# A change to a kernel

A Trainium2 kernel in Tile. Each change is traced through the code before it is run; then its result is given, and at the end why.

## The inputs

From the reference program:

~~~python
D_MODEL = 1024
BATCH = 1
SEQ = 1024
DEPTH = 2
CHUNK = 64
N_MIXERS = 2
FOX_HEADS = 8
FOX_HEAD_DIM = D_MODEL // FOX_HEADS
Q_BLOCK = 128
RET_HEADS = 4
RET_QK_DIM = D_MODEL // RET_HEADS
RET_V_DIM = 2 * D_MODEL // RET_HEADS
D_FF = -(-8 * D_MODEL // (3 * 256)) * 256
ROPE_BASE = 10000.0
EPS = 1e-6
N_FOX_LAYERS = (DEPTH + 1) // 2
N_RET_LAYERS = DEPTH // 2
kernel_name = "fox_retnet_interleaved_trunk"
_drawn_inputs = setup_inputs
def setup_inputs(seed: int = 0) -> dict:
    key = jax.random.key(seed)
    ks = jax.random.split(key, 12)
    f32 = jnp.float32
    x = jax.random.normal(ks[0], (BATCH, SEQ, D_MODEL), f32)
    norm_mix = 1.0 + 0.02 * jax.random.normal(ks[1], (DEPTH, D_MODEL), f32)
    norm_ffn = 1.0 + 0.02 * jax.random.normal(ks[2], (DEPTH, D_MODEL), f32)
    fox_w_in = jax.random.normal(ks[3], (N_FOX_LAYERS, D_MODEL, 3 * D_MODEL + FOX_HEADS), f32) * D_MODEL ** -0.5
    fox_b_f = 3.0 + 0.5 * jax.random.normal(ks[4], (N_FOX_LAYERS, FOX_HEADS), f32)
    fox_w_out = jax.random.normal(ks[5], (N_FOX_LAYERS, D_MODEL, D_MODEL), f32) * D_MODEL ** -0.5
    ret_w_in = jax.random.normal(ks[6], (N_RET_LAYERS, D_MODEL, 6 * D_MODEL), f32) * D_MODEL ** -0.5
    ret_w_out = jax.random.normal(ks[7], (N_RET_LAYERS, 2 * D_MODEL, D_MODEL), f32) * (2 * D_MODEL) ** -0.5
    ffn_w_in = jax.random.normal(ks[8], (DEPTH, D_MODEL, 2 * D_FF), f32) * D_MODEL ** -0.5
    ffn_w_out = jax.random.normal(ks[9], (DEPTH, D_FF, D_MODEL), f32) * D_FF ** -0.5
    final_norm = 1.0 + 0.02 * jax.random.normal(ks[10], (D_MODEL,), f32)
    return {"x": x, "norm_mix": norm_mix, "norm_ffn": norm_ffn,
            "fox_w_in": fox_w_in, "fox_b_f": fox_b_f, "fox_w_out": fox_w_out,
            "ret_w_in": ret_w_in, "ret_w_out": ret_w_out,
            "ffn_w_in": ffn_w_in, "ffn_w_out": ffn_w_out, "final_norm": final_norm}
def setup_inputs(seed=0):
    import zlib
    import numpy as np
    out = dict(_drawn_inputs(seed))
    spreads = {}
    factors = {}
    for name, (base, spread) in spreads.items():
        noise = np.random.default_rng([zlib.crc32(name.encode()), seed]).standard_normal(out[name].shape)
        drawn = base * np.exp(spread * noise) if base else spread * noise
        out[name] = __import__('jax').numpy.asarray(drawn.astype(out[name].dtype))
    for name, factor in factors.items():
        out[name] = (out[name] * factor).astype(out[name].dtype)
    return out
~~~

## The kernel

This version passes the check below. Parts that the changes do not touch are left out, as marked.

~~~python
from contextlib import ExitStack
import numpy as np
import concourse.bass as bass
import concourse.bass_isa as bass_isa
import concourse.tile as tile
from concourse import mybir
from concourse._compat import with_exitstack
F32 = mybir.dt.float32
F32R = mybir.dt.float32r
AF = mybir.ActivationFunctionType
ALU = mybir.AluOpType
PSUM = bass.MemoryType.PSUM
DRAM = bass.MemoryType.DRAM
P = 128
S = 1024
D = 1024
KT = D // P
H = 512
TB = S // P
EPS = 1e-6
FOX_HEADS = 8
RET_HEADS = 4
DFF = 2816
FT = DFF // P
CHUNK = 64
VF0 = 256 + FOX_HEADS
@with_exitstack
def trunk(ctx, tc, nc, d, out):
    cp = ctx.enter_context(tc.tile_pool(name="cp", bufs=1))
    yp = ctx.enter_context(tc.tile_pool(name="yp", bufs=16))
    dp = ctx.enter_context(tc.tile_pool(name="dp", bufs=1, space=DRAM))
    def const(name, shape):
        t = cp.tile(shape, F32, tag=name, name=name)
        nc.sync.dma_start(t, d[name])
        return t
    ones = cp.tile([P, P], F32, tag="ones", name="ones")
    nc.gpsimd.memset(ones, 1.0)
    zero = cp.tile([P, P], F32, tag="zero", name="zero")
    nc.scalar.activation(zero, ones, AF.Copy, scale=0.0)
    gains = cp.tile([P, 5, KT], F32, tag="gains", name="gains")
    nc.scalar.dma_start(gains, d["gains"])
    R = cp.tile([P, S], F32, tag="R", name="R")
    cnt = [0]
    def nm(s):
        cnt[0] += 1
        return f"{s}_{cnt[0]}"
    def small(shape, tag, bufs=2):
        return cp.tile(shape, F32, tag=tag, name=nm(tag), bufs=bufs)
    def wload(src, width=512):
        st = wp.tile([P, 512 + 16], F32, tag="st", name=nm("st"), bufs=2)[:, :width]
        nc.sync.dma_start(st, src)
        hi = wp.tile([P, 512 + 16], F32R, tag="wh", name=nm("wh"))[:, :width]
        lo = wp.tile([P, 512 + 16], F32R, tag="wl", name=nm("wl"))[:, :width]
        nc.scalar.copy(hi, st)
        nc.vector.tensor_tensor(lo, st, hi.bitcast(F32), op=ALU.subtract)
        return hi, lo
    def wtile(src, nk):
        parts = []
        for k in range(0, nk, 4):
            n = min(4, nk - k)
            hi, lo = wload(src[:, k * P:(k + n) * P], n * P)
            parts += [(hi[:, j * P:(j + 1) * P], lo[:, j * P:(j + 1) * P]) for j in range(n)]
        return parts
    def split(hi, lo, src):
        nc.scalar.copy(hi, src)
        nc.vector.tensor_tensor(lo, src, hi.bitcast(F32), op=ALU.subtract)
    def xtile():
        return (ap_.tile([P, S], F32R, tag="xh", name=nm("xh")),
                ap_.tile([P, S], F32R, tag="xl", name=nm("xl")))
    def mm3(ps, wts, acts, cols, first=True, last=True):
        n = len(wts)
        for k in range(n):
            wh, wl = wts[k]
            xh, xl = acts[k]
            nc.tensor.matmul(ps, wh, xh[:, cols], start=(first and k == 0), stop=False)
            nc.tensor.matmul(ps, wh, xl[:, cols], start=False, stop=False)
            nc.tensor.matmul(ps, wl, xh[:, cols], start=False, stop=(last and k == n - 1))
    HALF = (slice(0, H), slice(H, S))
    class Norm:
        def __init__(self, gi, pool, tag, acc_tag, bufs=2):
            self.gi, self.pool, self.tag, self.bufs = gi, pool, tag, bufs
            self.acc = [pool.tile([P, H], F32, tag=acc_tag, name=nm("acc"), bufs=2) for _ in range(2)]
            self.xg = []
            self.n = [0, 0]
        def feed(self, kt, halves, hi_lo=True):
            if hi_lo:
                g = gains[:, self.gi, kt:kt + 1]
                hi, lo = xtile()
                for h in range(2):
                    nc.scalar.activation(hi[:, HALF[h]], halves[h], AF.Copy, scale=g)
                    nc.vector.scalar_tensor_tensor(lo[:, HALF[h]], halves[h], g, hi[:, HALF[h]].bitcast(F32),
                                                   op0=ALU.mult, op1=ALU.subtract)
                self.xg.append((hi, lo))
        def square(self, h, src):
            if self.n[h] == 0:
                nc.scalar.activation(self.acc[h], src, AF.Square)
            else:
                q = self.pool.tile([P, H], F32, tag=self.tag, name=nm("sq"), bufs=self.bufs)
                nc.scalar.activation(q, src, AF.Square)
                nc.vector.tensor_tensor(self.acc[h], self.acc[h], q, op=ALU.add)
            self.n[h] += 1
    def rsqrt(v, n, r2=None):
        sd = small([P, n], "rs_a")
        nc.scalar.activation(sd, v, AF.Sqrt)
        r = small([P, n], "rs_b")
        nc.vector.reciprocal(r, sd)
        t = small([P, n], "rs_c")
        nc.vector.tensor_tensor(t, r, r, op=ALU.mult)
        nc.vector.tensor_tensor(t, t, v, op=ALU.mult)
        nc.vector.tensor_scalar(t, t, -0.5, 1.5, op0=ALU.mult, op1=ALU.add)
        if r2 is None:
            r2 = small([P, n], "rs_d")
        nc.vector.tensor_tensor(r2, r, t, op=ALU.mult)
        return r2
    def colsum(acc, mp, mtag):
        ps = mp.tile([P, H], F32, tag=mtag, name=nm("cs"))
        for b in range(4):
            nc.tensor.matmul(ps[:, b:b + 1], acc[:, b * P:(b + 1) * P], ones[:, 0:1], start=True, stop=True)
        return ps
    def rows(col, mp, mtag):
        ps = mp.tile([P, H], F32, tag=mtag, name=nm("rw"))
        for b in range(4):
            nc.tensor.matmul(ps[:, b * P:(b + 1) * P], col[:, b:b + 1].to_broadcast([P, P]), ident,
                             start=True, stop=True)
        return ps
    def rms(norm, mp, mtag, halves=(0, 1)):
        rc = small([P, TB], "rcol", 2)
        for h in halves:
            ps = colsum(norm.acc[h], mp, mtag)
            v = small([P, 4], "rv")
            nc.vector.tensor_scalar(v, ps[:, 0:4], 1.0 / D, EPS, op0=ALU.mult, op1=ALU.add)
            rsqrt(v, 4, rc[:, 4 * h:4 * h + 4])
        for h in halves:
            ps = rows(rc[:, 4 * h:4 * h + 4], mp, mtag)
            nc.scalar.copy(R[:, HALF[h]], ps)
        return rc
    xd = [dp.tile([P, S], F32, tag=f"xd{k}", name=f"xd{k}") for k in range(KT)]
    xd2 = [dp.tile([P, S], F32, tag=f"xe{k}", name=f"xe{k}") for k in range(KT)]
    with ExitStack() as fs:
        fp = fs.enter_context(tc.tile_pool(name="fox", bufs=2, reuse_waits="tile"))
        ap_ = fs.enter_context(tc.tile_pool(name="xg", bufs=KT, reuse_waits="tile"))
        wp = fs.enter_context(tc.tile_pool(name="wp", bufs=5, reuse_waits="tile"))
        mp = fs.enter_context(tc.tile_pool(name="foxp", bufs=1, space=PSUM, reuse_waits="tile"))
        od = [[dp.tile([P, S], F32, tag=f"od{h}{s}", name=f"od{h}{s}") for s in "hl"] for h in range(FOX_HEADS)]
        def mm_ps():
            return mp.tile([P, H], F32, tag="mm", name=nm("mm"), bufs=3)
        def half(tag, bufs=2):
            if tag in ("t", "x"):
                return yp.tile([P, H], F32, tag="y", name=nm(tag))
            return fp.tile([P, H], F32, tag=tag, name=nm(tag), bufs={"rec": 1, "o": 1}.get(tag, bufs))
        norm = Norm(0, fp, "acc", "mx")
        wk0 = None
        x0 = []
        for kt in range(KT):
            xs = []
            for h in range(2):
                t = half("t", 9)
                nc.sync.dma_start(t, d["xT"][:, kt, HALF[h]])
                xs.append(t)
            norm.feed(kt, xs)
            x0.append(xs)
            if kt == 0:
                wk0 = wtile(d["fox_qk"][1], KT)
        xg = norm.xg
        def proj_head(idx, evac):
            w = wk0 if idx == 1 else wtile(d["fox_qk"][idx], KT)
            for h in range(2):
                ps = mm_ps()
                mm3(ps, w, xg, HALF[h])
                evac(h, ps)
        def k_head(h):
            kh = fp.tile([P, S], F32R, tag="kh", name=nm("kh"))
            kl = fp.tile([P, S], F32R, tag="kl", name=nm("kl"))
            proj_head(2 * h + 1, lambda b, ps: split(kh[:, HALF[b]], kl[:, HALF[b]], ps))
            return kh, kl
        def q_head(h):
            qh = fp.tile([P, S], F32R, tag="qh", name=nm("qh"))
            ql = fp.tile([P, S], F32R, tag="ql", name=nm("ql"))
            def evac(b, ps):
                t = half("qf")
                nc.vector.tensor_tensor(t, ps, R[:, HALF[b]], op=ALU.mult)
                split(qh[:, HALF[b]], ql[:, HALF[b]], t)
            proj_head(2 * h, evac)
            return qh, ql
        def v_pair(p, rc):
            ws = []
            wid = VF0 if p == 0 else 256
            src = d["fox_v0"] if p == 0 else d["fox_v"][p - 1]
            for k in range(0, KT, 2):
                hi, lo = wload(src[:, k * wid:(k + 2) * wid], 2 * wid)
                ws += [(hi[:, j * wid:(j + 1) * wid], lo[:, j * wid:(j + 1) * wid]) for j in range(2)]
            vs = []
            z = small([P, TB, FOX_HEADS], "fz", 1) if p == 0 else None
            for b in range(TB):
                ps = mm_ps()
                tk = slice(b * P, (b + 1) * P)
                for k in range(KT):
                    xh, xl = xg[k]
                    wh, wl = ws[k]
                    nc.tensor.matmul(ps[:, :wid], xh[:, tk], wh, start=(k == 0), stop=False)
                    nc.tensor.matmul(ps[:, :wid], xh[:, tk], wl, start=False, stop=False)
                    nc.tensor.matmul(ps[:, :wid], xl[:, tk], wh, start=False, stop=(k == KT - 1))
                vh = fp.tile([P, 256], F32R, tag="vh", name=nm("vh"), bufs=12)
                vl = fp.tile([P, 256], F32R, tag="vl", name=nm("vl"), bufs=12)
                r = rc[:, b:b + 1]
                nc.scalar.activation(vh, ps[:, :256], AF.Copy, scale=r)
                nc.vector.scalar_tensor_tensor(vl, ps[:, :256], r, vh.bitcast(F32), op0=ALU.mult, op1=ALU.subtract)
                if p == 0:
                    nc.vector.scalar_tensor_tensor(z[:, b, :], ps[:, 256:VF0], r, bf, op0=ALU.mult, op1=ALU.add)
                vs.append((vh, vl))
            return vs, z
        def decay_bias(z):
            n = TB * FOX_HEADS
            zz = z.rearrange("p b h -> p (b h)")
            m = small([P, n], "f_m", 1)
            sg = small([P, n], "f_sg", 1)
            s = small([P, n], "f_s", 1)
            s2 = small([P, n], "f_s2", 1)
            a = small([P, n], "f_a", 1)
            nc.vector.tensor_scalar(m, zz, -1.0, None, op0=ALU.mult)
            nc.vector.tensor_tensor(m, m, zz, op=ALU.min)
# ... lines 222 to 233 left out
            nc.vector.tensor_scalar(m, zz, 0.0, None, op0=ALU.min)
            lf = small([P, n], "f_lf", 1)
            nc.vector.scalar_tensor_tensor(lf, a, -2.0, m, op0=ALU.mult, op1=ALU.add)
            ps = mp.tile([P, H], F32, tag="ms", name=nm("c"))
            nc.tensor.matmul(ps[:, 0:n], tri, lf, start=True, stop=True)
            nc.tensor.matmul(ps[:, n:2 * n], ones, lf, start=True, stop=True)
            pre = small([P, TB + 1, FOX_HEADS], "f_pre", 1)
            nc.vector.memset(pre[:, 0, :], 0.0)
            for b in range(TB):
                nc.vector.tensor_tensor(pre[:, b + 1, :], pre[:, b, :],
                                        ps[:, n + b * FOX_HEADS:n + (b + 1) * FOX_HEADS], op=ALU.add)
            c = small([P, TB, FOX_HEADS], "f_c", 1)
            nc.vector.tensor_tensor(c, ps[:, 0:n].rearrange("p (b h) -> p b h", b=TB), pre[:, 0:TB, :], op=ALU.add)
            dk = []
            for qh in range(2):
                t = small([P, TB, FOX_HEADS], f"f_d{qh}", 1)
                for b in range(TB):
                    nc.vector.tensor_tensor(t[:, b, :], pre[:, 4 * qh + 2, :], c[:, b, :], op=ALU.subtract)
                dk.append(t)
            return dk
        last_o = []
        def attend(h, kk, qq, vs, dk, rks):
            kh, kl = kk
            qh_, ql_ = qq
            vc = slice((h % 2) * P, (h % 2 + 1) * P)
            for qb in range(2):
                nkb = 4 * qb + 4
                ts = []
                mx = half("mx")
                for kb in range(nkb):
                    dg = kb - 4 * qb
                    c0 = max(0, min(dg, 2)) * P
                    ps = mp.tile([P, H], F32, tag="st", name=nm("st"), bufs=2)
                    ks = slice(kb * P, (kb + 1) * P)
                    qs = slice(qb * H + c0, (qb + 1) * H)
                    nc.tensor.matmul(ps[:, c0:], kh[:, ks], qh_[:, qs], start=True, stop=False)
                    nc.tensor.matmul(ps[:, c0:], kh[:, ks], ql_[:, qs], start=False, stop=False)
                    nc.tensor.matmul(ps[:, c0:], kl[:, ks], qh_[:, qs], start=False, stop=True)
                    t = half("t", 9)
                    nc.scalar.activation(t[:, c0:], ps[:, c0:], AF.Identity, scale=rks[:, kb:kb + 1],
                                         bias=dk[qb][:, kb, h:h + 1])
                    if dg >= 0:
                        w = (dg + 1) * P - c0
                        nc.gpsimd.affine_select(t[:, c0:c0 + w], t[:, c0:c0 + w], pattern=[[1, w]],
                                                compare_op=ALU.is_ge, fill=-1e30, base=c0 - dg * P,
                                                channel_multiplier=-1)
                    if kb == 0:
                        if qb == 0:
                            nc.gpsimd.tensor_copy(mx, t)
                    elif kb == 1 and qb == 1:
                        nc.vector.tensor_tensor(mx, ts[0][0], t, op=ALU.max)
                    else:
                        nc.vector.tensor_tensor(mx[:, c0:], mx[:, c0:], t[:, c0:], op=ALU.max)
                    ts.append((t, c0))
                M = half("M")
                nc.gpsimd.partition_all_reduce(M, mx, channels=P, reduce_op=bass_isa.ReduceOp.max)
                pv = mp.tile([P, H], F32, tag="pv", name=nm("pv"), bufs=2)
                acc = half("acc")
                for kb, (t, c0) in enumerate(ts):
                    nc.vector.tensor_tensor(t[:, c0:], t[:, c0:], M[:, c0:], op=ALU.subtract)
                    nc.scalar.activation(t[:, c0:], t[:, c0:], AF.Exp)
                    ph = fp.tile([P, H], F32R, tag="ph", name=nm("ph"), bufs=3)
                    pl = fp.tile([P, H], F32R, tag="pl", name=nm("pl"), bufs=3)
                    split(ph[:, c0:], pl[:, c0:], t[:, c0:])
                    vh, vl = vs[kb]
                    nc.tensor.matmul(pv[:, c0:], vh[:, vc], ph[:, c0:], start=(kb == 0), stop=False)
                    nc.tensor.matmul(pv[:, c0:], vh[:, vc], pl[:, c0:], start=False, stop=False)
                    nc.tensor.matmul(pv[:, c0:], vl[:, vc], ph[:, c0:], start=False, stop=(kb == nkb - 1))
                    if kb == 0:
                        if qb == 0:
                            nc.gpsimd.tensor_copy(acc, t)
                    elif kb == 1 and qb == 1:
                        nc.vector.tensor_tensor(acc, ts[0][0], t, op=ALU.add)
                    else:
                        nc.vector.tensor_tensor(acc[:, c0:], acc[:, c0:], t[:, c0:], op=ALU.add)
                sm = half("M")
                nc.gpsimd.partition_all_reduce(sm, acc, channels=P, reduce_op=bass_isa.ReduceOp.add)
                rec = half("rec")
                nc.scalar.activation(rec, sm, AF.Ln)
                nc.scalar.activation(rec, rec, AF.Exp, scale=-1.0)
                nc.vector.tensor_tensor(sm, sm, rec, op=ALU.mult)
                nc.vector.scalar_tensor_tensor(rec, sm, 2.0, rec, op0=ALU.subtract, op1=ALU.mult)
# ... lines 316 to 322 left out
                oh = fp.tile([P, H], F32R, tag="ph", name=nm("oh"), bufs=3)
                ol = fp.tile([P, H], F32R, tag="pl", name=nm("ol"), bufs=3)
# ... lines 325 to 327 left out
        def reload(h):
            hi, lo = xtile()
            nc.sync.dma_start(hi.bitcast(F32), od[h][0])
            dma = nc.sync.dma_start(lo.bitcast(F32), od[h][1])
            reloads.append(dma.ins)
            return hi, lo
# ... lines 334 to 341 left out
        bf = cp.tile([P, FOX_HEADS], F32, tag="bf", name="bf")
# ... lines 343 to 357 left out
        norm = Norm(1, fp, "acc", "mx")
        xs = []
        for n in range(KT):
            w = wtile(d["fox_o"][n], KT)
            hv = []
            for b in range(2):
                tg, nb = (("mm", 3), ("mm", 3), ("mm", 3), ("st", 2), ("st", 2), ("pv", 2))[(2 * n + b) % 6]
                ps = mp.tile([P, H], F32, tag=tg, name=nm("op"), bufs=nb)
# ... lines 366 to 374 left out
    bp = ctx.enter_context(tc.tile_pool(name="big", bufs=56, reuse_waits="tile"))
    yq = ctx.enter_context(tc.tile_pool(name="yq", bufs=4, reuse_waits="tile"))
    sp = ctx.enter_context(tc.tile_pool(name="sp", bufs=6, reuse_waits="tile"))
    mp = ctx.enter_context(tc.tile_pool(name="mp", bufs=1, space=PSUM, reuse_waits="tile"))
    NB = 7
    def bu(s="b"):
        return bp.tile([P, H], F32R, tag="b", name=nm(s))
    def mm_ps():
        return mp.tile([P, H], F32, tag="mm", name=nm("mm"), bufs=NB)
    def qu(s):
        return yq.tile([P, H], F32, tag="q", name=nm(s))
    def bsplit(src, g=None):
        hi, lo = bu(), bu()
        if g is None:
            split(hi, lo, src)
        else:
            nc.scalar.activation(hi, src, AF.Copy, scale=g)
            nc.vector.scalar_tensor_tensor(lo, src, g, hi.bitcast(F32), op0=ALU.mult, op1=ALU.subtract)
        return hi, lo
    class Combos:
        NAMES = ("B11", "T2", "T1", "T3", "B21", "B22", "T4")
        def __init__(self, gi):
            self.gi = gi
            self.t = {n: [None] * 4 for n in self.NAMES}
            self.rest = []
        def feed(self, j, e, o, fresh=True):
            def gained(k, u):
                t = [qu("xg") if k == 0 else yu("xg") for _ in range(2)] if fresh else u
                for h in range(2):
                    nc.scalar.activation(t[h], u[h], AF.Copy, scale=gains[:, self.gi, k:k + 1])
                return t
            e, o = gained(2 * j, e), gained(2 * j + 1, o)
            t1 = sp.tile([P, H], F32, tag="sc", name=nm("t1"), bufs=4)
            t2 = sp.tile([P, H], F32, tag="sc", name=nm("t2"), bufs=4)
# ... lines 409 to 416 left out
        def finish(self):
            for n in self.NAMES[3:]:
                for j in range(4):
                    self.t[n][j] = bsplit(self.rest[j][n])
        def get(self, n):
            return self.t[n]
    class Stored:
        def __init__(self, name):
            self.d = {n: dp.tile([P, 4 * H], F32, tag=name + n, name=name + n) for n in Combos.NAMES}
            self.t = {}
        def put(self, j, e, o):
            t1, t2, t4 = qu("t1"), qu("t2"), qu("t4")
            nc.vector.tensor_tensor(t1, e[1], e[0], op=ALU.subtract)
            nc.vector.tensor_tensor(t2, o[1], t1, op=ALU.subtract)
            nc.vector.tensor_tensor(e[1], o[1], e[1], op=ALU.subtract)
            nc.vector.tensor_tensor(t4, o[0], t2, op=ALU.subtract)
            for n, t in zip(Combos.NAMES, (e[0], t2, t1, e[1], o[0], o[1], t4)):
                nc.sync.dma_start(self.d[n][:, j * H:(j + 1) * H], t)
        def get(self, n):
            if n not in self.t:
                self.t[n] = []
                for i in range(2):
                    st = sp.tile([P, 1024], F32, tag="st", name=nm("st"), bufs=5)
                    nc.sync.dma_start(st, self.d[n][:, i * 1024:(i + 1) * 1024])
                    self.t[n] += [bsplit(st[:, HALF[j]]) for j in range(2)]
            return self.t[n]
    def wsplit(src):
        hi = sp.tile([P, 512], F32R, tag="wh", name=nm("wh"))
        lo = sp.tile([P, 512], F32R, tag="wl", name=nm("wl"))
        split(hi, lo, src)
        return hi, lo
    class Blocks:
        def __init__(self, src):
            self.s1, self.ready = None, {}
            sts = []
            for i in range(2):
                st = sp.tile([P, 1024], F32, tag="st", name=nm("st"), bufs=5)
                nc.sync.dma_start(st, src[:, i * 1024:(i + 1) * 1024])
                sts.append(st)
            self.a11, self.a12 = sts[0][:, 0:512], sts[0][:, 512:1024]
            self.a21, self.a22 = sts[1][:, 0:512], sts[1][:, 512:1024]
        def sums(self, early=False):
            if early:
                self.s1, self.s2 = qu("s1"), qu("s2")
            else:
                self.s1 = sp.tile([P, 512], F32, tag="sc", name=nm("s1"), bufs=4)
                self.s2 = sp.tile([P, 512], F32, tag="sc", name=nm("s2"), bufs=4)
            nc.vector.tensor_tensor(self.s1, self.a21, self.a22, op=ALU.add)
            nc.vector.tensor_tensor(self.s2, self.s1, self.a11, op=ALU.subtract)
        def early(self):
            self.ready["A11"] = wsplit(self.a11)
            self.sums(True)
            self.ready["S2"] = wsplit(self.s2)
# ... lines 470 to 487 left out
    PRODUCTS = (("A11", "B11", "a"), ("S2", "T2", "b"), ("S1", "T1", "c"), ("S3", "T3", "b"),
                ("A12", "B21", "a"), ("S4", "B22", "c"), ("A22", "T4", "b"))
    def yu(s):
        return yp.tile([P, H], F32, tag="y", name=nm(s))
    class Products:
        def __init__(self, src, X):
            self.w, self.X, self.banks = src if isinstance(src, Blocks) else Blocks(src), X, {}
        def __call__(self, i):
            n, t, bk = PRODUCTS[i]
# ... lines 497 to 504 left out
            for j in range(4):
                js = slice(j * P, (j + 1) * P)
                th, tl = tt[j]
                f = new and j == 0
                nc.tensor.matmul(ps, hi[:, js], th, start=f, stop=False, skip_group_check=not new)
                nc.tensor.matmul(ps, hi[:, js], tl, start=False, stop=False, skip_group_check=not new)
                nc.tensor.matmul(ps, lo[:, js], th, start=False, stop=(j == 3), skip_group_check=not new)
    def pair_acc(src, X, y, first):
        prod = Products(src, X)
        banks = prod.banks
        if first:
            y.update({n: yu(n) for n in ("11", "12", "21", "22")}, p=qu("p"))
        def add(n, bk):
            nc.vector.tensor_tensor(y[n], banks[bk], y[n], op=ALU.add)
        def put(n, bk):
            nc.scalar.copy(y[n], banks[bk]) if first else add(n, bk)
        prod(0)
        put("p", "a")
# ... lines 523 to 534 left out
    def paired_out(wsrc, stored, scale_rows, xold):
        ys = [{} for _ in range(4)]
        out = [[None, None] for _ in range(KT)]
        for g, X in enumerate(stored):
            for n in range(4):
# ... lines 540 to 545 left out
                for i in range(2):
                    for h in range(2):
# ... lines 548 to 550 left out
                        xo = sp.tile([P, H], F32, tag="xo", name=nm("xo"), bufs=2)
# ... lines 552 to 555 left out
    def pair_T(src, X):
        prod = Products(src, X)
        banks = prod.banks
        prod(0)
        p1 = yu("p1")
        nc.scalar.copy(p1, banks["a"])
        prod(1)
        u2 = yu("u2")
        nc.vector.tensor_tensor(u2, banks["b"], p1, op=ALU.add)
        prod(2)
        prod(3)
        u3 = yu("u3")
        nc.vector.tensor_tensor(u3, banks["b"], p1, op=ALU.add)
        c22 = yu("c22")
        nc.vector.tensor_tensor(c22, banks["c"], u3, op=ALU.add)
        prod(4)
# ... lines 572 to 576 left out
    def pair_N(srcs, X):
        ws = [Blocks(s) for s in srcs]
        banks = {}
        def prod(n, t, bk):
            parts = [w.get(n) for w in ws]
            new = bk not in banks
            if new:
                banks[bk] = [mm_ps(), mm_ps()]
            for s in range(2):
                ps = banks[bk][s]
                for b in range(2):
                    o = ps[:, b * 256:(b + 1) * 256]
                    tk = slice((2 * s + b) * P, (2 * s + b + 1) * P)
                    for j in range(4):
                        hi, lo = parts[j // 2]
                        js = slice(j % 2 * 256, (j % 2 + 1) * 256)
                        th, tl = X.get(t)[j]
                        f = new and j == 0 and b == 0
# ... lines 595 to 598 left out
        prod(*PRODUCTS[0])
        p1 = [yu("p1"), yu("p1")]
        for s in range(2):
            nc.scalar.copy(p1[s], banks["a"][s])
        for w in ws:
            w.sums()
        prod(*PRODUCTS[1])
        u2, u3, c22 = [[yu(x), yu(x)] for x in ("u2", "u3", "c22")]
        for s in range(2):
            nc.vector.tensor_tensor(u2[s], banks["b"][s], p1[s], op=ALU.add)
        prod(*PRODUCTS[2])
        prod(*PRODUCTS[3])
        for s in range(2):
            nc.vector.tensor_tensor(u3[s], banks["b"][s], p1[s], op=ALU.add)
            nc.vector.tensor_tensor(c22[s], banks["c"][s], u3[s], op=ALU.add)
        prod(*PRODUCTS[4])
        prod(*PRODUCTS[5])
        for s in range(2):
            nc.vector.tensor_tensor(u2[s], banks["c"][s], u2[s], op=ALU.add)
        prod(*PRODUCTS[6])
        for s in range(2):
            nc.vector.tensor_tensor(p1[s], banks["b"][s], p1[s], op=ALU.add)
            nc.scalar.copy(u3[s], banks["a"][s])
        return u3, u2, p1, c22
    def wtile2(src, nk):
        parts = []
        for k in range(0, nk, 4):
            n = min(4, nk - k)
            st = sp.tile([P, 1024], F32, tag="st", name=nm("st"), bufs=5)
            nc.sync.dma_start(st[:, :n * P], src[:, k * P:(k + n) * P])
            hi = sp.tile([P, 512], F32R, tag="wh", name=nm("wh"))
            lo = sp.tile([P, 512], F32R, tag="wl", name=nm("wl"))
            split(hi[:, :n * P], lo[:, :n * P], st[:, :n * P])
            parts += [(hi[:, j * P:(j + 1) * P], lo[:, j * P:(j + 1) * P]) for j in range(n)]
        return parts
    def mm_u(ps, wts, acts, h):
        n = len(wts)
        for k in range(n):
            wh, wl = wts[k]
            xh, xl = acts[k][h]
            nc.tensor.matmul(ps, wh, xh, start=(k == 0), stop=False)
            nc.tensor.matmul(ps, wh, xl, start=False, stop=False)
            nc.tensor.matmul(ps, wl, xh, start=False, stop=(k == n - 1))
    def load_units(src, gate=None):
        r = []
        st = sp.tile([P, 1024], F32, tag="st", name=nm("st"), bufs=5)
        nc.sync.dma_start(st, src)
        if gate is not None:
            gt = sp.tile([P, 1024], F32, tag="st", name=nm("st"), bufs=5)
            nc.sync.dma_start(gt, gate)
            nc.vector.tensor_tensor(st, st, gt, op=ALU.mult)
        for h in range(2):
            r.append(bsplit(st[:, HALF[h]]))
        return r
    def out_proj(wsrc, y, acts, xnew, gi, nextw):
        norm = Norm(gi, sp, "sc", "sacc", 4)
        X = Combos(gi)
        for n in range(KT):
            if n == KT - 2:
                nw = Blocks(nextw)
                nw.early()
            w = wtile2(wsrc[n, :, -len(acts) * P:], len(acts))
            for h in range(2):
                ps = mm_ps()
                mm_u(ps, w, acts, h)
                u = y[n][h]
                nc.vector.tensor_tensor(u, ps, u, op=ALU.add)
                norm.square(h, u)
                nc.sync.dma_start(xnew[n][:, HALF[h]], u)
            if n % 2:
                X.feed(n // 2, y[n - 1], y[n])
        X.finish()
        return X, norm, nw
    def ffn(i, X, nrm, xold, xnew, last, nw):
        ad = [dp.tile([P, S], F32, tag=f"ad{i}_{f}", name=f"ad{i}_{f}") for f in range(16, FT)]
        stored = [Stored(f"ac{i}_{g}_") for g in range(2)]
        for f in range(FT):
            c11, c12, c21, c22, t = pair_T(nw if f == 0 and nw else d["ffn_in"][i, f], X)
            if f == 0:
                rms(nrm, mp, "ms")
            nc.vector.tensor_tensor(t, c11, R[:, HALF[0]], op=ALU.mult)
            nc.scalar.activation(t, t, AF.Silu)
            nc.vector.tensor_tensor(c12, c12, R[:, HALF[1]], op=ALU.mult)
            nc.scalar.activation(c12, c12, AF.Silu)
            nc.vector.tensor_tensor(c21, c21, t, op=ALU.mult)
            nc.vector.tensor_tensor(c22, c22, c12, op=ALU.mult)
            if f < 16:
                if f % 2 == 0:
                    even = (c21, c22)
                else:
                    stored[f // 8].put(f % 8 // 2, even, (c21, c22))
                continue
            nc.vector.tensor_tensor(c21, c21, R[:, HALF[0]], op=ALU.mult)
            nc.vector.tensor_tensor(c22, c22, R[:, HALF[1]], op=ALU.mult)
            nc.sync.dma_start(ad[f - 16][:, HALF[0]], c21)
            nc.sync.dma_start(ad[f - 16][:, HALF[1]], c22)
        y = paired_out(d["ffn_out_pairs"][i], stored, True, xold)
        wsrc = d["ffn_out"][i]
        acts = [load_units(t) for t in ad]
        if not last:
            return out_proj(wsrc, y, acts, xnew, 2, d["ret_qk"][1])
        norm = Norm(4, sp, "sc", "sacc", 4)
        ws = []
        for n in range(KT):
            w = []
            for k in (0, 4):
                wid = min(4, len(ad) - k) * P
                st = sp.tile([P, 1024], F32, tag="st", name=nm("st"), bufs=5)[:, :wid]
                nc.sync.dma_start(st, wsrc[n, :, k * P:k * P + wid])
                hi, lo = bu()[:, :wid], bu()[:, :wid]
                split(hi, lo, st)
                w += [(hi[:, j * P:(j + 1) * P], lo[:, j * P:(j + 1) * P]) for j in range(wid // P)]
            ws.append(w)
        for h in range(2):
            for n in range(KT):
                u = y[n][h]
                ps = mm_ps()
                mm_u(ps, ws[n], acts, h)
                nc.vector.tensor_tensor(u, ps, u, op=ALU.add)
                norm.square(h, u)
            rms(norm, mp, "ms", (h,))
            for n in range(KT):
                u = y[n][h]
                nc.vector.scalar_tensor_tensor(u, u, gains[:, 4, n:n + 1], R[:, HALF[h]],
                                               op0=ALU.mult, op1=ALU.mult)
                nc.sync.dma_start(out[:, n, HALF[h]], u)
        return None
    X = Combos(1)
    for j in range(4):
        X.feed(j, xs[2 * j], xs[2 * j + 1], False)
    X.finish()
    X, nrm, nw = ffn(0, X, norm, xd, xd2, False, None)
    qd = [[dp.tile([P, S], F32, tag=f"qd{k}", name=f"qd{k}") for k in range(2 * h, 2 * h + 2)] for h in range(RET_HEADS)]
    kd = [[dp.tile([P, S], F32, tag=f"kd{k}", name=f"kd{k}") for k in range(2 * h, 2 * h + 2)] for h in range(RET_HEADS)]
    vd = [dp.tile([P, 2 * D], F32, tag=f"vd{k}", name=f"vd{k}") for k in range(TB)]
    gd = [dp.tile([P, S], F32, tag=f"gd{k}", name=f"gd{k}") for k in range(16)]
    zd = [dp.tile([P, S], F32, tag=f"zd{k}", name=f"zd{k}") for k in range(16)]
    gpn = const("ret_gpn", [P, 2, RET_HEADS, TB])
    cos, sin = [qu("cos") for _ in range(2)], [qu("sin") for _ in range(2)]
    for h in range(2):
        nc.sync.dma_start(cos[h], d["ret_cos"][:, HALF[h]])
        nc.sync.dma_start(sin[h], d["ret_sin"][:, HALF[h]])
    def rotated(src, dst):
        c11, c12, c21, c22, t = pair_T(src, X)
        for h, (t1, t2) in enumerate(((c11, c21), (c12, c22))):
            m1, m2 = yu("m1"), yu("m2")
            m3 = t if h == 0 else yu("m3")
            nc.vector.tensor_tensor(m1, t1, cos[h], op=ALU.mult)
            nc.vector.tensor_tensor(m2, t1, sin[h], op=ALU.mult)
            nc.vector.tensor_tensor(m3, t2, sin[h], op=ALU.mult)
            nc.vector.tensor_tensor(t2, t2, cos[h], op=ALU.mult)
            nc.gpsimd.tensor_tensor(m1, m1, m3, op=ALU.subtract)
            nc.gpsimd.tensor_tensor(m2, m2, t2, op=ALU.add)
            nc.sync.dma_start(dst[0][:, HALF[h]], m1)
            nc.sync.dma_start(dst[1][:, HALF[h]], m2)
    def values(h):
        cc = pair_N((d["ret_v"][2 * h], d["ret_v"][2 * h + 1]), X)
        for i, c in enumerate(cc):
            th, ch = i % 2, i // 2
            for s in range(2):
                for b in range(2):
                    col = h * 512 + ch * 256
                    nc.sync.dma_start(vd[4 * th + 2 * s + b][:, col:col + 256], c[s][:, b * 256:(b + 1) * 256])
    def gates(p):
        c11, c12, c21, c22, t = pair_T(d["ret_g"][p], X)
        if p == 0:
            rcs.append(rms(nrm, mp, "ms"))
        for k, h, c in ((0, 0, c11), (0, 1, c12), (1, 0, c21), (1, 1, c22)):
            o = t if c is c11 else c
            nc.vector.tensor_tensor(o, c, R[:, HALF[h]], op=ALU.mult)
            nc.scalar.activation(o, o, AF.Silu)
            nc.sync.dma_start(gd[2 * p + k][:, HALF[h]], o)
    rcs = []
    for h in range(RET_HEADS):
        rotated(nw if h == 0 else d["ret_qk"][1 + 2 * h], kd[h])
        gates(2 * h)
        rotated(d["ret_qk"][2 * h], qd[h])
        values(h)
        gates(2 * h + 1)
    rc = rcs[0]
    r2 = small([P, TB], "r2", 1)
    nc.vector.tensor_tensor(r2, rc, rc, op=ALU.mult)
    kap = small([P, RET_HEADS, TB], "kap", 1)
    rho = small([P, RET_HEADS, TB], "rho", 1)
    rho2 = small([P, RET_HEADS, TB], "rho2", 1)
    for h in range(RET_HEADS):
        nc.vector.tensor_tensor(kap[:, h, :], gpn[:, 0, h, :], r2, op=ALU.mult)
# ... lines 786 to 789 left out
    def load_v(h, b):
        st = sp.tile([P, 1024], F32, tag="st", name=nm("st"), bufs=5)[:, :512]
        nc.sync.dma_start(st, vd[b][:, h * 512:(h + 1) * 512])
        sm = small([P, 1], "vsum", 3)
        hi, lo = bu(), bu()
        nc.scalar.activation(hi, st, AF.Copy, accum_out=sm)
        m = small([P, 1], "vmean", 3)
        nc.vector.tensor_scalar(m, sm, -1.0 / 512, None, op0=ALU.mult)
        nc.scalar.activation(hi, st, AF.Identity, bias=m)
        nc.vector.scalar_tensor_tensor(lo, st, m, hi.bitcast(F32), op0=ALU.add, op1=ALU.subtract)
        return hi, lo
    def load_k(h):
        ks, kf = [], []
        for e in range(2):
            st = sp.tile([P, 1024], F32, tag="st", name=nm("st"), bufs=5)
            nc.sync.dma_start(st, kd[h][e])
            ks.append([bsplit(st[:, HALF[i]]) for i in range(2)])
            kf.append(st)
        kt = []
        for i in range(2):
            ps = mm_ps()
            for b in range(2):
                for e in range(2):
                    tk = slice((2 * i + b) * P, (2 * i + b + 1) * P)
                    c = (2 * b + e) * P
                    nc.tensor.matmul(ps[:, c:c + P], kf[e][:, tk], ident, start=True, stop=True)
            hi, lo = bu(), bu()
            for b in range(2):
                r = kap[:, h, 2 * i + b:2 * i + b + 1]
                c = slice(b * 256, (b + 1) * 256)
                nc.scalar.activation(hi[:, c], ps[:, c], AF.Copy, scale=r)
                nc.vector.scalar_tensor_tensor(lo[:, c], ps[:, c], r, hi[:, c].bitcast(F32),
                                               op0=ALU.mult, op1=ALU.subtract)
            kt += [(hi[:, b * 256:(b + 1) * 256], lo[:, b * 256:(b + 1) * 256]) for b in range(2)]
        return ks, kt
    def state(kt, vv):
        r = []
        for e in range(2):
            ps = mm_ps()
            es = slice(e * P, (e + 1) * P)
            for b in range(4):
                kh, kl = kt[b]
# ... lines 832 to 834 left out
                nc.tensor.matmul(ps, kl[:, es], vh, start=False, stop=(b == 3))
            r.append(bsplit(ps))
        return r
    heads = {}
    def prepare(h):
        kk, kt = load_k(h)
        qq = [load_units(qd[h][e]) for e in range(2)]
        vv = [load_v(h, b) for b in range(TB)]
        heads[h] = [kk, kt, qq, vv, None, []]
    def scores(h, ib, dg):
        kk, _, qq = heads[h][:3]
        jb = 4 * ib + dg
        c0 = min(dg, 2) * P
        ps = mm_ps()
        js = slice(dg * P, (dg + 1) * P)
        for e in range(2):
            kh, kl = kk[e][ib]
            qh, ql = qq[e][ib]
            nc.tensor.matmul(ps[:, c0:], kh[:, js], qh[:, c0:], start=(e == 0), stop=False)
            nc.tensor.matmul(ps[:, c0:], kh[:, js], ql[:, c0:], start=False, stop=False)
            nc.tensor.matmul(ps[:, c0:], kl[:, js], qh[:, c0:], start=False, stop=(e == 1))
        ah = sp.tile([P, H], F32R, tag="wh", name=nm("ah"))
        al = sp.tile([P, H], F32R, tag="wl", name=nm("al"))
        kc = kap[:, h, jb:jb + 1]
        if dg == 3:
            zs = slice(c0, c0 + P)
            nc.scalar.copy(ah[:, zs], zero)
            nc.vector.tensor_copy(al[:, zs], zero)
        ds_ = slice(dg * P, (dg + 1) * P)
        tmp = sp.tile([P, H], F32, tag="sc", name=nm("atd"), bufs=4)[:, :P]
        nc.vector.scalar_tensor_tensor(tmp, ps[:, ds_], kc, mask[:, h * P:(h + 1) * P], op0=ALU.mult, op1=ALU.mult)
        split(ah[:, ds_], al[:, ds_], tmp)
        c1 = (dg + 1) * P
        if c1 < H:
            nc.scalar.activation(ah[:, c1:], ps[:, c1:], AF.Copy, scale=kc)
            nc.vector.scalar_tensor_tensor(al[:, c1:], ps[:, c1:], kc, ah[:, c1:].bitcast(F32),
                                           op0=ALU.mult, op1=ALU.subtract)
        return ah, al
    def weighted(h, ib, dg, a, yps):
        ah, al = a
        vh, vl = heads[h][3][4 * ib + dg]
        c0 = min(dg, 2) * P
        for vt in range(4):
            vs = slice(vt * P, (vt + 1) * P)
            nc.tensor.matmul(yps[vt][:, c0:], vh[:, vs], ah[:, c0:], start=(ib == 0 and dg == 0), stop=False)
            nc.tensor.matmul(yps[vt][:, c0:], vh[:, vs], al[:, c0:], start=False, stop=False)
            nc.tensor.matmul(yps[vt][:, c0:], vl[:, vs], ah[:, c0:], start=False, stop=(dg == 3))
    def crossed(h, yps):
        qq, st_ = heads[h][2], heads[h][4]
        for vt in range(4):
            vs = slice(vt * P, (vt + 1) * P)
            for e in range(2):
                sh, sl = st_[e]
                qh, ql = qq[e][1]
                nc.tensor.matmul(yps[vt], sh[:, vs], qh, start=(e == 0), stop=False)
                nc.tensor.matmul(yps[vt], sh[:, vs], ql, start=False, stop=False)
                nc.tensor.matmul(yps[vt], sl[:, vs], qh, start=False, stop=False)
    def finish(h, ib, yps):
        acc = sp.tile([P, H], F32, tag="sacc", name=nm("yacc"), bufs=2)
        ys = []
        for vt in range(4):
            y = yu("yt")
            nc.scalar.copy(y, yps[vt])
            if vt == 0:
                nc.scalar.activation(acc, y, AF.Square)
            else:
                sq = yu("sq")
                nc.scalar.activation(sq, y, AF.Square)
                nc.vector.tensor_tensor(acc, acc, sq, op=ALU.add)
            ys.append(y)
        cs = colsum(acc, mp, "ms")
        var = small([P, 4], "yv")
        rs = slice(4 * ib, 4 * ib + 4)
        nc.vector.scalar_tensor_tensor(var, cs[:, 0:4], 1.0 / 512, rho2[:, h, rs], op0=ALU.mult, op1=ALU.mult)
        nc.vector.tensor_scalar(var, var, EPS, None, op0=ALU.add)
        r = rsqrt(var, 4)
        fac = small([P, 4], "yf")
        nc.vector.tensor_tensor(fac, r, rho[:, h, rs], op=ALU.mult)
        fb = rows(fac, mp, "ms")
        for vt in range(4):
            nc.vector.tensor_tensor(ys[vt], ys[vt], fb, op=ALU.mult)
            if h < 1:
                g = yu("g")
                nc.sync.dma_start(g, gd[4 * h + vt][:, HALF[ib]])
                nc.vector.tensor_tensor(ys[vt], ys[vt], g, op=ALU.mult)
# ... lines 920 to 942 left out
    acts = [load_units(*t) for t in zg[:8]]
    for n in range(KT):
        w = wtile2(d["ret_o"][n], 8)
        for h in range(2):
# ... lines 947 to 949 left out
            xo = sp.tile([P, H], F32, tag="xo", name=nm("xo"), bufs=2)
# ... lines 951 to 954 left out
def _cols(w, width):
    k, n = w.shape
    return np.ascontiguousarray(
        w.reshape(k // P, P, n // width, width).transpose(2, 1, 0, 3).reshape(n // width, P, (k // P) * width))
def _alt(w, i):
    k, n = w.shape
    return w.reshape(k, n // 256, 2, P)[:, :, i].reshape(k, n // 2)
def _quad(u, v, js):
    r = [w.reshape(KT // 2, 2, P, -1)[list(js)].transpose(2, 1, 0, 3).reshape(P, 2, -1) for w in (u, v)]
    return np.ascontiguousarray(np.concatenate(r, axis=1).reshape(P, -1))
def _pairs(u, v, width):
    n = u.shape[1] // width
    return np.stack([_quad(u[:, i * width:(i + 1) * width], v[:, i * width:(i + 1) * width], range(4)) for i in range(n)])
def _col_pairs(w):
    return _pairs(_alt(w, 0), _alt(w, 1), P)
# ... lines 970 to 989 left out
def kernel(**inputs):
# ... lines 991 to 993 left out
    arr = _constants()
    def cols(v):
        return v.reshape(-1, KT, P).transpose(2, 0, 1)
    arr["xT"] = np.ascontiguousarray(a["x"][0].T.reshape(KT, P, S).transpose(1, 0, 2))
# ... lines 998 to 1019 left out
    d = {k: nc.dram_tensor(k, v.shape, mybir.dt.from_np(v.dtype), kind="ExternalInput").ap() for k, v in arr.items()}
    out = nc.dram_tensor("outT", (P, KT, S), F32, kind="ExternalOutput").ap()
# ... lines 1022 to 1027 left out
~~~

## The check

Each version is built for the chip and then run in the instruction-level simulator with its race detector on. The run must end, and the outputs must be finite and agree with the reference within bounds. A version can fail by a data race, a semaphore race, a deadlock, NaN or inf, wrong values, a read of memory that it has not written, or a refusal by the build. The simulator fills memory that was never written with NaN and refuses most reads of bytes that still belong to an earlier tile. Tile gives a tile its slot at its first write; tiles of one tag take their slots in the order in which the code first writes them, while other ready work may be reordered; a deadlock over slots is found when the kernel is built.

## Change 1, to the kernel above

~~~diff
--- before.py
+++ after.py
@@ -91,13 +91,14 @@
                     nc.vector.scalar_tensor_tensor(lo[:, HALF[h]], halves[h], g, hi[:, HALF[h]].bitcast(F32),
                                                    op0=ALU.mult, op1=ALU.subtract)
                 self.xg.append((hi, lo))
-        def square(self, h, src):
-            if self.n[h] == 0:
-                nc.scalar.activation(self.acc[h], src, AF.Square)
+        def square(self, h, src, cols=slice(0, H), first=None):
+            acc = self.acc[h][:, cols]
+            if self.n[h] == 0 if first is None else first:
+                nc.scalar.activation(acc, src, AF.Square)
             else:
-                q = self.pool.tile([P, H], F32, tag=self.tag, name=nm("sq"), bufs=self.bufs)
+                q = self.pool.tile([P, H], F32, tag=self.tag, name=nm("sq"), bufs=self.bufs)[:, :cols.stop - cols.start]
                 nc.scalar.activation(q, src, AF.Square)
-                nc.vector.tensor_tensor(self.acc[h], self.acc[h], q, op=ALU.add)
+                nc.vector.tensor_tensor(acc, acc, q, op=ALU.add)
             self.n[h] += 1
     def rsqrt(v, n, r2=None):
         sd = small([P, n], "rs_a")
@@ -112,14 +113,14 @@
             r2 = small([P, n], "rs_d")
         nc.vector.tensor_tensor(r2, r, t, op=ALU.mult)
         return r2
-    def colsum(acc, mp, mtag):
+    def colsum(acc, mp, mtag, nb=4):
         ps = mp.tile([P, H], F32, tag=mtag, name=nm("cs"))
-        for b in range(4):
+        for b in range(nb):
             nc.tensor.matmul(ps[:, b:b + 1], acc[:, b * P:(b + 1) * P], ones[:, 0:1], start=True, stop=True)
         return ps
-    def rows(col, mp, mtag):
+    def rows(col, mp, mtag, nb=4):
         ps = mp.tile([P, H], F32, tag=mtag, name=nm("rw"))
-        for b in range(4):
+        for b in range(nb):
             nc.tensor.matmul(ps[:, b * P:(b + 1) * P], col[:, b:b + 1].to_broadcast([P, P]), ident,
                              start=True, stop=True)
         return ps
@@ -631,11 +632,11 @@
             split(hi[:, :n * P], lo[:, :n * P], st[:, :n * P])
             parts += [(hi[:, j * P:(j + 1) * P], lo[:, j * P:(j + 1) * P]) for j in range(n)]
         return parts
-    def mm_u(ps, wts, acts, h):
+    def mm_u(ps, wts, acts, h, cols=slice(0, H)):
         n = len(wts)
         for k in range(n):
             wh, wl = wts[k]
-            xh, xl = acts[k][h]
+            xh, xl = (t[:, cols] for t in acts[k][h])
             nc.tensor.matmul(ps, wh, xh, start=(k == 0), stop=False)
             nc.tensor.matmul(ps, wh, xl, start=False, stop=False)
             nc.tensor.matmul(ps, wl, xh, start=False, stop=(k == n - 1))
@@ -709,19 +710,27 @@
                 split(hi, lo, st)
                 w += [(hi[:, j * P:(j + 1) * P], lo[:, j * P:(j + 1) * P]) for j in range(wid // P)]
             ws.append(w)
-        for h in range(2):
+        for c0, c1 in ((0, 512), (512, 768), (768, 1024)):
+            h, wid = c0 // H, c1 - c0
+            cs = slice(c0 - h * H, c1 - h * H)
+            us = []
             for n in range(KT):
-                u = y[n][h]
+                u = y[n][h][:, cs]
                 ps = mm_ps()
-                mm_u(ps, ws[n], acts, h)
-                nc.vector.tensor_tensor(u, ps, u, op=ALU.add)
-                norm.square(h, u)
-            rms(norm, mp, "ms", (h,))
+                mm_u(ps[:, :wid], ws[n], acts, h, cs)
+                nc.vector.tensor_tensor(u, ps[:, :wid], u, op=ALU.add)
+                norm.square(h, u, cs, n == 0)
+                v = yu("v")[:, :wid]
+                nc.scalar.activation(v, u, AF.Copy, scale=gains[:, 4, n:n + 1])
+                us.append(v)
+            nb = wid // P
+            ps = colsum(norm.acc[h][:, cs], mp, "ms", nb)
+            v = small([P, nb], "rv")
+            nc.vector.tensor_scalar(v, ps[:, 0:nb], 1.0 / D, EPS, op0=ALU.mult, op1=ALU.add)
+            ps = rows(rsqrt(v, nb), mp, "ms", nb)
             for n in range(KT):
-                u = y[n][h]
-                nc.vector.scalar_tensor_tensor(u, u, gains[:, 4, n:n + 1], R[:, HALF[h]],
-                                               op0=ALU.mult, op1=ALU.mult)
-                nc.sync.dma_start(out[:, n, HALF[h]], u)
+                nc.vector.tensor_tensor(us[n], us[n], ps[:, :wid], op=ALU.mult)
+                nc.sync.dma_start(out[:, n, c0:c1], us[n])
         return None
     X = Combos(1)
     for j in range(4):
~~~

### Trace

1. The hunks in order.
 - `Norm.square` gains `cols` and `first`. It touches slices of `self.acc[h]` (tag "sacc") and of `q` (tag "sc", 4 slots).
 - `colsum` and `rows` gain `nb`. They touch the one-slot PSUM tag "ms".
 - `mm_u` gains `cols` and slices the moving operands of `acts`.
 - The tail of `ffn` with `last` true now walks column groups (0,512), (512,768), (768,1024). It adds `v = yu("v")` (pool `yp`, tag "y"), a ScalarE scaling, its own colsum, `rsqrt` and rows, and a multiply straight from PSUM. The write to `R` and the in-place scaling of `u` are gone.

2. `square` for other callers. `out_proj` calls `norm.square(h, u)`, so `cols` is 0:512 and `first` is None. The expression parses as `(self.n[h] == 0) if first is None else first`, the old test. `q[:, :512]` is the whole tile. In the tail, group (512,768) gives h=1, cs=0:256, and group (768,1024) gives h=1, cs=256:512. Each has `first` true at n=0, so each half of `acc[1]` is written by the Square before any add reads it. This closes.

3. `mm_u`. `xh, xl = (t[:, cols] for t in acts[k][h])` unpacks a pair of tiles into two slices. With 6 units (`range(16, FT)`, FT=22), k runs over 0..5, and `ws[n]` holds 4+2 pairs. The output `ps[:, :256]` meets a moving operand 256 wide, and `start=(k == 0)` opens one group per bank. The shapes agree.

4. Statistics. For nb=2, `colsum(norm.acc[h][:, cs], ...)` reads columns 0:128 and 128:256 of the slice and fills `ps[:, 0:2]`. `v` is [P,2], and `rsqrt(v, 2)` takes "rs_a" to "rs_d" tiles that earlier uses had at width 4 or more, so the slots are large enough. `rows` writes 2*128 = 256 columns, just what `ps[:, :wid]` reads. For nb=4 it is 512. No unwritten column is read.

5. "ms" has one slot. Colsum's tile is read by the `tensor_scalar` into `v`, and only then does rows need the slot, whose data depends on that `tensor_scalar` anyway. The rows tile is last read by the eighth multiply, and the next group's colsum comes after that in the code. No cycle arises here. The multiply has one PSUM input and one SBUF input, which the Trainium skill's PSUM page allows for VectorE. The name `v` is rebound to the statistic after the n loop, while the scaled tiles remain in `us`, so nothing is lost.

6. The new tiles of tag "y". Does a slot exist for `v` at n=0? `yp` is created with `bufs=16`, and both `yu` and the fox `half("t")` draw from its tag "y". At the tail, the live tiles are those that `y` holds. `paired_out` starts with `ys = [{} for _ in range(4)]`, and `pair_acc` on its first call does `y.update({n: yu(n) for n in ("11", "12", "21", "22")}, p=qu("p"))`. That is 4 × 4 = 16 tiles of tag "y". The result is `out = [[None, None] for _ in range(KT)]`, 8 × 2 = 16 entries.

7. Are those 16 entries the 16 yu tiles? The filling lines of `paired_out` are partly left out. The capacities answer most of it. The entries are [P, 512] F32, all kept until the tail. Pool `yq` has 4 slots, "sc" 4, "xo" 2, "sacc" 2 and "st" 5. Pool "big" has 56: `acts` takes 6 × 2 × 2 = 24 and `ws` takes 8 × 2 × 2 = 32, which fills it. No other printed pool can hold 16 accumulators. The other user agrees: `Combos.feed` writes `qu("xg") if k == 0 else yu("xg")`. At its first unit the gained copies go to `yq`, which frees two "y" slots, and only then do copies go to `yu`. That is the pattern of a tag with all 16 slots occupied.

8. First trip by hand, group (0,512), n=0. `u = y[0][0][:, 0:512]`. The product goes to a "mm" bank, the add writes `u` in place, and the Square reads it. So far no "y" slot is asked for. Then `v = yu("v")` has its first write in `nc.scalar.activation(v, u, AF.Copy, scale=...)`. That needs a free slot of tag "y".

9. Which slot could be free? A slot returns when every access of its tile is done.
 - `y[0][0]` is read by this same activation, which cannot run before `v` has its slot.
 - `y[1][0]` to `y[7][0]` are each updated in trips n=1..7 and read there by activations writing later `v` tiles. Tag "y" tiles are first written in code order, so those follow the n=0 tile.
 - `y[0][1]` to `y[7][1]` are needed in groups (512,768) and (768,1024), later still.
 All 16 are held, and each release sits at or behind the instruction that wants the slot.

10. Could reordering free one? Even if the adds and squares of all other n ran early, each `y[n][0]` still has its own activation into a `v` as last reader. The second-half tiles likewise feed `v` tiles of later groups. Every release passes through some write of a `v`, and the first of these has no slot. It is a closed circle on any schedule.

11. Did the old code avoid it? Its tail scaled `u` in place with `scalar_tensor_tensor(u, u, ...)` and sent `u` out, taking no "y" tile. So the demand for a seventeenth slot is new. Middle and last trips would be fine once one slot was free, since each `v` lets `y[n][0]` go, but the partial groups are tighter: in (512,768) `y[n][1]` stays live for the last group, leaving 8 slots for 8 `v` tiles.

12. Weighing. Arithmetic, shapes, PSUM use and operand rules close in steps 2 to 5. The single fault is the slot cycle at the first `v`: 16 slots, 16 live tiles, and a reader of one of them writing the seventeenth. It holds on every schedule and is met during the build's slot allocation, before any value is computed. The remaining doubt is only the unseen filling lines of `paired_out`, narrowed by step 7. The forecast is a deadlock found when the kernel is built.

Verdict before the run: it deadlocks (chance of passing: 4 in 100).

### Result

The version deadlocked.

~~~text
DeadlockException: Deadlock detected!
Tile v_4818_23793 (needed by I-23794, InstActivation from kernel.py::724) is waiting for a slot of tag 'y' of pool 'yp' (bufs=16); all of that tag's slots are held by 11_4395_22186, 11_4491_22463, 11_4517_22600, 11_4543_22737, 12_4396_22187, 12_4492_22464, 12_4518_22601, 12_4544_22738, 21_4397_22188, 21_4493_22465, 21_4519_22602, 21_4545_22739, 22_4398_22189, 22_4494_22466, 22_4520_22603, 22_4546_22740.
Tile cs_4870_24206 (needed by I-24207, InstMatmult from kernel.py::119) is waiting for a slot of tag 'ms' of pool 'mp' (bufs=1); all of that tag's slots are held by rw_4846_23987.
If the tiles on a line above must be live at the same time, raise bufs= for their tag or give some of them another tag.
  line 1031, in kernel: with tile.TileContext(nc, schedule_with_timeline_sim=True) as tc:
~~~

## Trying a fix

Steps 6 to 10 found it: `v_4818` is the first `v = yu("v")`, and tag "y" is filled by the sixteen "11", "12", "21", "22" accumulators. The waiting `cs_4870` behind `rw_4846` only follows. The scaling needs storage that takes no slot; `u` itself serves after its Square.

~~~diff
--- before.py
+++ after.py
@@ -721,7 +721,6 @@
                 nc.vector.tensor_tensor(u, ps[:, :wid], u, op=ALU.add)
                 norm.square(h, u, cs, n == 0)
-                v = yu("v")[:, :wid]
-                nc.scalar.activation(v, u, AF.Copy, scale=gains[:, 4, n:n + 1])
-                us.append(v)
+                nc.scalar.activation(u, u, AF.Copy, scale=gains[:, 4, n:n + 1])
+                us.append(u)
             nb = wid // P
             ps = colsum(norm.acc[h][:, cs], mp, "ms", nb)
~~~

No seventeenth "y" tile is requested, so the first circle is gone and the rows tile on "ms" can be released by its eight multiplies. The Square reads `u` before the in-place scaling, so the statistic stays ungained. The column groups are disjoint, so a store of 0:256 does not meet work on 256:512. The rest is a second fault hidden in the narrower statistics, which steps 2 to 5 make unlikely. Chance of passing: 93 in 100.

The patched version passed the check.

The run confirms that scaling `u` in place removes the slot circle and that the outputs agree with the reference; the patched version was not run on a chip. The patch cures the fault for the check. It gives up only the separate gained copy: the scaling now has to follow the Square of the same `u`. The three column groups, the narrower statistics and the multiply from PSUM all stay.

## Why change 1 failed

Tiles of one tag are first written in code order, so no later `v` can pass the blocked first one, and the activation that asks for the slot is itself a reader of one of the tiles that hold the tag full. The rule is Tile's slot order. Before the change, the in-place `scalar_tensor_tensor(u, u, ...)` protected these lines, since it asked for no tile of tag "y".

On a chip. The build stops while the instructions are being ordered, so no program exists and nothing reaches a chip.

The trace in hindsight. The forecast was right, and for the real cause. Steps 8 to 10 decided it, and they hold. Step 5's reading holds up too: the wait on "ms" is downstream of the missing `v`, and with only the `v` lines changed the patched version passed.

Step 7 inferred, past left-out lines of `paired_out`, that the 16 entries are the `yu` tiles. The holders listed at the failed build settle that doubt. Step 11's account of the later groups, 8 live tiles plus 8 `v` tiles, is arithmetic that no run tested, since the patched version makes no `v` tile of tag "y".

To carry over. When a change replaces an in-place update with a new tile from a shared tag, count the tiles of that tag still live at the new tile's first write. If they fill `bufs` and each release needs that write or a later one of the same tag, the build deadlocks.
